# A change to a kernel

A Trainium2 kernel in raw Bass. Each change is traced through the code before it is run; then its result is given, and at the end why.

## The inputs

From the reference program:

~~~python
D_MODEL = 1024
BATCH = 1
SEQ = 1024
DEPTH = 2
SC_GROUPS = 8
SC_GROUP_DIM = 64
SC_WIDTH = SC_GROUPS * SC_GROUP_DIM
CONV_WIDTH = 3
ATT_HEADS = 8
HEAD_DIM = 64
IDX_HEADS = 4
IDX_DIM = 64
TOPK_MAX = 256
Q_BLOCK = 128
ROT_DIM = HEAD_DIM // 4
ROPE_THETA = 500000.0
IDX_SCALE = (IDX_HEADS * IDX_DIM) ** -0.5
ATT_SCALE = HEAD_DIM ** -0.5
SG_GROUPS = 8
SG_GROUP_DIM = 64
SG_WIDTH = SG_GROUPS * SG_GROUP_DIM
SG_CHUNK = 128
GLA_HEADS = 4
GLA_DK = 64
GLA_DV = 128
GLA_RANK = 16
GLA_CHUNK = 64
GATE_NORMALIZER = 16.0
D_FF = 2816
EPS = 1e-6
LN_EPS = 1e-5
N_EVEN = (DEPTH + 1) // 2
N_ODD = DEPTH // 2
EVEN_SIZES = (3 * SC_WIDTH, ATT_HEADS * HEAD_DIM, HEAD_DIM, HEAD_DIM, IDX_HEADS * IDX_DIM, IDX_DIM, IDX_HEADS)
EVEN_COLS = int(sum(EVEN_SIZES))
EVEN_SPLIT = tuple(int(c) for c in np.cumsum(EVEN_SIZES)[:-1])
EVEN_MIX = SC_WIDTH + ATT_HEADS * HEAD_DIM
ODD_COLS = int(sum(ODD_SIZES))
ODD_SPLIT = tuple(int(c) for c in np.cumsum(ODD_SIZES)[:-1])
def setup_inputs(seed: int = 0) -> dict:
    key = jax.random.key(seed)
    ks = iter(jax.random.split(key, 32))
    def nrm(shape, scale):
        return jax.random.normal(next(ks), shape, jnp.float32) * scale
    def gain(shape):
        return 1.0 + nrm(shape, 0.1)
    x = nrm((BATCH, SEQ, D_MODEL), 1.0)
    offsets = jax.random.randint(next(ks), (BATCH, 1), 0, 1024, dtype=jnp.int32)
    positions = jnp.arange(SEQ, dtype=jnp.int32)[None, :] + offsets
    return {
        'x': x,
        'positions': positions,
        'ev_norm': gain((N_EVEN, D_MODEL)),
        'ev_w_in': nrm((N_EVEN, D_MODEL, EVEN_COLS), D_MODEL ** -0.5),
        'sc_conv_w': nrm((N_EVEN, CONV_WIDTH, SC_WIDTH), CONV_WIDTH ** -0.5),
        'q_norm': gain((N_EVEN, HEAD_DIM)),
        'k_norm': gain((N_EVEN, HEAD_DIM)),
        'ev_w_out': nrm((N_EVEN, EVEN_MIX, D_MODEL), EVEN_MIX ** -0.5),
        'od_norm': gain((N_ODD, D_MODEL)),
        'od_w_in': nrm((N_ODD, D_MODEL, ODD_COLS), D_MODEL ** -0.5),
        'sg_ln_g': gain((N_ODD, SG_WIDTH)),
        'sg_ln_b': nrm((N_ODD, SG_WIDTH), 0.1),
        'sg_w': nrm((N_ODD, SG_GROUPS, SG_CHUNK, SG_CHUNK), SG_CHUNK ** -0.5),
        'sg_b': gain((N_ODD, SG_GROUPS, SG_CHUNK)),
        'gla_w_gate': nrm((N_ODD, GLA_RANK, GLA_HEADS * GLA_DK), GLA_RANK ** -0.5),
        'gla_b_gate': nrm((N_ODD, GLA_HEADS * GLA_DK), 0.1),
        'gla_o_norm': gain((N_ODD, GLA_DV)),
        'od_w_out': nrm((N_ODD, ODD_MIX, D_MODEL), ODD_MIX ** -0.5),
        'ffn_norm': gain((DEPTH, D_MODEL)),
        'ffn_w_up': nrm((DEPTH, D_MODEL, 2 * D_FF), D_MODEL ** -0.5),
        'ffn_conv_w': nrm((DEPTH, CONV_WIDTH, 2 * D_FF), CONV_WIDTH ** -0.5),
        'ffn_conv_b': nrm((DEPTH, 2 * D_FF), 0.01),
        'ffn_w_down': nrm((DEPTH, D_FF, D_MODEL), D_FF ** -0.5),
    }
def setup_inputs(seed=0):
    import zlib
    import numpy as np
    out = dict(_drawn_inputs(seed))
    spreads = {}
    factors = {'q_norm': 5.163, 'k_norm': 4.957, 'gla_b_gate': 4.522, 'ffn_conv_b': 6.054}
    for name, (base, spread) in spreads.items():
        noise = np.random.default_rng([zlib.crc32(name.encode()), seed]).standard_normal(out[name].shape)
        drawn = base * np.exp(spread * noise) if base else spread * noise
        out[name] = __import__('jax').numpy.asarray(drawn.astype(out[name].dtype))
    for name, factor in factors.items():
        out[name] = (out[name] * factor).astype(out[name].dtype)
    return out
~~~

## The kernel

This version passes the check below. Parts that the changes do not touch are left out, as marked.

~~~python
from contextlib import ExitStack
import concourse.bass as bass
from concourse import mybir
F32 = mybir.dt.float32
F16 = mybir.dt.float16
I32 = mybir.dt.int32
U8 = mybir.dt.uint8
ALU = mybir.AluOpType
ACT = mybir.ActivationFunctionType
AX_X = mybir.AxisListType.X
P = 128
D = 1024
T = 1024
KT = D // P
NB = T // P
HALF = 512
W_SCALE = 256.0
W_UNSCALE = 1.0 / W_SCALE
# ... lines 19 to 21 left out
HEADS, HD = 8, 64
# ... lines 23 to 28 left out
NH_NORM = HEADS + 1
# ... lines 30 to 40 left out
FT = D_FF // P
TM_STEPS = 5
# ... lines 43 to 48 left out
SEARCH = BY_DVE + BY_ACT
# ... lines 50 to 52 left out
VECTOR_MIX_BITS = [at + MIX_EVERY * i for at in (MIX_PROD, MIX_NEAR_TAP, MIX_FAR_TAP, MIX_SECOND, MIX_LOW) for i in range(4)]
SHARED = 2
LOW_AT_BIT = {2: 1, 3: 4, 4: 6, 5: 9, 6: 12, 7: 14, 8: 17, 9: 20, 10: 22, 11: 25}
SEARCH_BEGIN_STEPS = 12
SHARED_BY_DVE = [bit for bit in range(SEARCH_BITS) if bit not in VECTOR_MIX_BITS]
SIGN_BIT = -2 ** 31
# ... lines 59 to 66 stand in the diff
_n = 0
for _k, _v in VEC_ROWS.items():
    VEC_AT[_k] = _n
    _n += _v
NVEC = _n
POOL_NORMS = (1, 3)
def build(nc, t, out):
    ctx = ExitStack()
    with ctx:
# ... lines 76 to 82 left out
        xT = sb("xT", [P, KT, T])
# ... lines 84 to 87 left out
        work = sb("work", [P, 4, T])
# ... lines 89 to 99 left out
        arena_all = sb("arena", [P, A_FRONT + A_WORDS])
        arena = arena_all[:, A_FRONT:]
        def view(at, shape, dt=F32):
# ... lines 103 to 106 left out
            assert -A_FRONT <= at and at + words <= A_WORDS, (at, words)
            v = arena_all[:, A_FRONT + at:A_FRONT + at + words]
# ... lines 109 to 112 left out
            elif len(shape) == 3:
# ... lines 114 to 119 left out
        q_st = view(0, [HEADS, T], F16)
# ... lines 121 to 143 left out
        tw_raw = [stage[:, 0, 0:EV_TM], stage[:, 1, 0:EV_TM]] + [view(at, [EV_TM]) for at in TW_RAW[2:]]
# ... lines 145 to 150 left out
        mix_hi = view(13344, [KT, T], F16)
        mix_lo = view(17440, [KT, T], F16)
        att = view(21536, [2, T])
        score_negated = att[:, 1, 512:512 + P * (SHARED + 1)]
# ... lines 155 to 160 left out
        sums = small[:, 40:56].rearrange("p (b h) -> p b h", h=HEADS)
# ... lines 162 to 165 left out
        flag_rows = att.bitcast(U8).rearrange("p a b -> p (a b)"), work[:, 0:2, :].bitcast(U8).rearrange("p a b -> p (a b)")
# ... lines 167 to 237 left out
        w_parts, w_split, unit_done = sem("w_parts"), sem("w_split"), sem("unit_done")
# ... lines 239 to 243 left out
        tm_done, tm_copied, tm_step, rms9_ready = sem("tm_done"), sem("tm_copied"), sem("tm_step"), sem("rms9_ready")
# ... lines 245 to 248 left out
        early_added, EARLY0 = rope_act, 7
        early_copied, COPIED0 = rms9_ready, NB
        copy_added, COPY_ADDED0 = tm_high, NB
# ... lines 252 to 298 left out
        unit0, ring0 = {}, {}
# ... lines 300 to 314 left out
        GROUPS = [(0, 6), (6, 6), (12, 4), (16, 6)]
# ... lines 316 to 322 left out
        DOWN_AT = {(layer, g): 10 + layer * (20 + 8 * (len(GROUPS) - 1)) + 8 * g for layer in range(2) for g in range(len(GROUPS))}
        OD_AT = DOWN_AT[0, len(GROUPS) - 1] + 10
        X_ALL = DOWN_AT[1, len(GROUPS) - 1] + 10
        ITEMS = []
# ... lines 327 to 388 left out
        def raw_of(p, u):
# ... lines 390 to 392 left out
            at = n * (ITEMS[p][2] % 2) if n <= HALF else 0
            return stage[:, u, at:at + n]
        def raw_pair(p):
# ... lines 396 to 398 left out
            at = n * (ITEMS[p][2] % 2) if n <= HALF else 0
            return stage[:, :, at:at + n]
# ... lines 401 to 412 left out
        def diag_at(p, b, hh):
            at = 2 * (NB * p + b) + hh
            return vstat[:, at // NB, at % NB:at % NB + 1]
# ... lines 416 to 439 left out
        for b in range(NB):
            for h in range(HEADS):
                for s0 in range(0, b + 1, 4):
                    add_tile(b, h, s0, min(b + 1, s0 + 4))
                if h == OUT_AFTER and b >= 1:
                    add_tile(b - 1, None, 0, 4)
        add_tile(NB - 1, None, 0, 4)
        def score_banks(b, h):
# ... lines 448 to 453 stand in the diff
                dst = [m[:, 4:8, b * P:(b + 1) * P] for m in (mix_hi, mix_lo)]
            else:
                dst = [m[:, h % 2, s0 * P:s1 * P].rearrange("p (k m) -> p k m", m=P) for m in (pT_hi, pT_lo)]
            return dst, ps[:, bank, 0:(s1 - s0) * P].rearrange("p (k m) -> p k m", m=P)
# ... lines 458 to 471 left out
        def _(sp):
# ... lines 473 to 479 left out
            at = VEC_AT
# ... lines 481 to 487 left out
            ):
                sp.dma_start(vrows[at[name]:at[name] + VEC_ROWS[name], :], src).then_inc(vec_landed, 16)
# ... lines 490 to 514 left out
            def ffn_stream(layer):
# ... lines 516 to 525 left out
                sp.wait_ge(unit_done, ring0[("ev_out", "od_out")[layer]] + 1)
# ... lines 527 to 542 left out
                if layer == 0:
                    for n, (kind, i) in enumerate(WOVEN, unit0["down0c_and_tm"]):
# ... lines 545 to 548 left out
                        elif kind == "tm":
# ... lines 550 to 578 left out
        def _(pool):
# ... lines 580 to 592 left out
            G = nc.gpsimd
# ... lines 594 to 644 left out
            def split_ring(n, u, words, ring, low_at=None):
                s = u % 2
                split(n, s, stage[:, s, 0:words], w_scaled[:, 0:words], w_hi[:, s, 0:words], w_lo[:, s, 0:words], ring, low_at=low_at)
# ... lines 648 to 675 left out
            def su_first(layer, p):
# ... lines 677 to 686 left out
                G.tensor_tensor(sums_a[:, 0, :], up[:, 0, :], up[:, 1, :], ALU.add).then_inc(su_sum, 1)
# ... lines 688 to 724 left out
            def split_woven(down_words):
                for n, (kind, i) in enumerate(WOVEN, unit0["down0c_and_tm"]):
# ... lines 727 to 743 left out
                    else:
# ... lines 745 to 747 left out
                        ring = None if late else ring0["down0c"] + (i if kind == "down" else 6 + i)
                        split(n, s, stage[:, s, 0:words], w_scaled[:, 0:words], hi, lo, ring)
            def ffn_split(layer):
# ... lines 751 to 776 left out
                for m in range(KT):
                    split_ring(unit0["down1c"] + m, m, nf * P, ring0["down1c"] + m)
# ... lines 779 to 787 left out
            nc.gpsimd.tensor_copy(qk_gain[:, 0:HEADS * HD].rearrange("p (h d) -> p h d", d=HD),
                                  qk_raw[:, 0:HD].unsqueeze(1).broadcast_to([P, HEADS, HD])).then_inc(gain_made, 1)
            nc.gpsimd.tensor_copy(qk_gain[:, HEADS * HD:], qk_raw[:, HD:2 * HD]).then_inc(gain_made, 1)
# ... lines 791 to 797 left out
            def mixer_high(i):
                pool.wait_ge(a_f, i + 3)
                nc.gpsimd.tensor_scalar(mix_hi[:, i, :], work[:, 1, :], 1.0, 1.0, ALU.mult, ALU.mult).then_inc(a_hi, 1)
            for u in range(12):
                split_ring(unit0["ev_sc"] + u, u, 1024, ring0["ev_sc"] + u if u >= 2 else None, LOW_AT_BIT.get(u))
                if u >= 3 and u % 3 == 0:
                    mixer_tap(u // 3 - 1)
                if u >= 3 and u % 3 == 1:
                    mixer_high(u // 3 - 1)
            split_ring(unit0["ev_out_a"], 0, EARLY_KS * P, ring0["ev_out_a"])
            split_ring(unit0["ev_out_a"] + 1, 1, EARLY_KS * P, ring0["ev_out_a"] + 1)
            with pool.Fori(0, 1) as i:
# ... lines 810 to 824 stand in the diff
                pool.wait_ge(ranked, b - 1)
                nc.gpsimd.tensor_scalar(s, s, value, -PENALTY, ALU.is_le, ALU.mult).then_inc(pick_step, 1)
                pool.wait_ge(pick_step, 2 * (b - 2) + 1)
# ... lines 828 to 833 stand in the diff
            split_section("od_r_b", 2, 1, peeled=2)
            pool.wait_ge(wm_copied, 2)
            nc.gpsimd.affine_select(out=wmT, in_=wmT, compare_op=ALU.is_ge, fill=0.0, base=0,
                                    pattern=[[0, SG_GROUPS], [1, P]], channel_multiplier=-1).then_inc(wm_ready, 1)
            pool.wait_ge(odd_landed, 16 * 7)
# ... lines 839 to 847 left out
            for j in range(6):
# ... lines 849 to 852 left out
                if j == 2:
# ... lines 854 to 857 left out
                    pool.wait_ge(unit_done, ring0["od_out_a"])
# ... lines 859 to 866 left out
        def _(pe):
# ... lines 868 to 982 left out
            def ffn(layer):
# ... lines 984 to 1017 left out
                def down():
                    f0, nf = GROUPS[-1]
                    at = DOWN_AT[layer, len(GROUPS) - 1]
# ... lines 1021 to 1035 left out
                    pe.wait_ge(x_added, at + 2)
# ... lines 1037 to 1043 left out
                    with pe.Fori(0, 2) as i:
                        for mi in range(2):
                            pe.wait_ge(x_added, i * 2 + (at + 3 + mi))
# ... lines 1047 to 1108 left out
            def odd():
# ... lines 1110 to 1314 left out
                with pe.Fori(0, 2) as i:
                    for mi in range(2):
                        pe.wait_ge(x_added, i * 2 + (2 + OD_AT + 1 + mi))
                        pe.wait_ge(w_split, i * 2 + (unit0["od_out"] + 3 + mi))
                        three_pass(mi, 4, mix_hi, mix_lo, 4, pair(HEAD_PAIR[mi]), True, True).then_inc(unit_done, 1)
                tail_units(OD_AT, 4, (tail_hi, tail_lo), mix_hi, mix_lo, 4, HEAD_PAIR,
# ... lines 1321 to 1411 left out
            for n in range(12):
                pe.wait_ge((a_cg, a_prod, a_f)[n % 3], 1)
                if n >= 4:
                    i0, g0 = divmod(n - 4, 3)
                    pe.wait_ge((a_cg, a_prod, a_f)[g0], i0 + (2, 2, 3)[g0])
                pe.wait_ge(w_split, unit0["ev_sc"] + n + 1)
# ... lines 1418 to 1428 stand in the diff
                    for hf in range(2):
                        last = mm(early_pair(m)[:, hf * HALF:(hf + 1) * HALF], w, a[:, k, hf * HALF:(hf + 1) * HALF],
                                  start=(k == 0 and pss == 0), stop=(k == EARLY_KS - 1 and pss == 2))
                if k == EARLY_KS - 1:
                    last.then_inc(unit_done, 1)
            def early_unit(m):
                if m == 0:
                    pe.wait_ge(a_f, 5)
                elif m == 1:
                    pe.wait_ge(a_cg, 5)
                elif m == 2:
                    pe.wait_ge(a_prod, 5)
                else:
                    pe.wait_ge(early_added, EARLY0 + m - 2)
                pe.wait_ge(w_split, unit0["ev_out_a"] + m + 1)
                three_pass(m % 2, EARLY_KS, mix_hi, mix_lo, 0, early_pair(m), True, True).then_inc(unit_done, 1)
            def scores(n):
                b, h = divmod(n, HEADS)
                L = P * (b + 1)
# ... lines 1448 to 1454 stand in the diff
                        last = mm(dst[:, c:min(L, c + HALF)], q_st[:, h, b * P:(b + 1) * P],
                                  rows[:, c:min(L, c + HALF)], start=(rows is k_hh), stop=(rows is k_ll))
# ... lines 1457 to 1463 stand in the diff
                    pe.wait_ge(exp_done, HEADS * b + h + 1)
                for tile in head_tiles[b, h]:
                    _, _, bank, s0, s1 = tiles[tile]
                    if tile >= 3:
                        pe.wait_ge(p_lo, tile - 2)
                    for s in range(s0, s1):
                        src = o_tok[:, s * P:(s + 1) * P] if h is None else att[:, h % 2, s * P:(s + 1) * P]
                        last = tr(ps[:, bank, (s - s0) * P:(s - s0 + 1) * P], src, ident[:])
                    last.then_inc(p_turned, 1)
            def weigh(n):
                b, h = divmod(n, HEADS)
# ... lines 1475 to 1480 left out
                                  start=(s == 0 and pss == 0), stop=(s == b and pss == 2))
                last.then_inc(pv_done, 1)
            for m in range(EARLY_ALONE):
                early_unit(m)
# ... lines 1485 to 1491 stand in the diff
                b, h = divmod(n, HEADS)
                if n in EARLY_PIECES:
                    early_piece(*EARLY_PIECES[n])
                if n + 2 < HEADS * NB:
# ... lines 1496 to 1501 left out
            weigh(HEADS * NB - 2)
            weigh(HEADS * NB - 1)
            turn(NB - 1, None)
            pe.wait_ge(a_mix, 4)
            with pe.Fori(0, 3) as i:
                for mi in range(2):
                    pe.wait_ge(x_added, i * 2 + (EV_AT + 1 + mi))
                    pe.wait_ge(w_split, i * 2 + (unit0["ev_out"] + 1 + mi))
                    three_pass(mi, KT - EARLY_KS, mix_hi, mix_lo, EARLY_KS, pair(mi), True, True,
                               {4: (p_lo, len(tiles))} if mi == 0 else {}).then_inc(unit_done, 1)
            tail_units(EV_AT, KT - EARLY_KS, (tail_hi, tail_lo), mix_hi, mix_lo, EARLY_KS, (0, 1),
# ... lines 1513 to 1518 left out
        def _(act):
# ... lines 1520 to 1526 left out
            def square_tokens(b):
# ... lines 1528 to 1532 left out
                A(rms8[:, b:b + 1], rms8[:, b:b + 1], ACT.Sqrt, bias=eps[:, 0:1], scale=1.0 / D).then_inc(tok_rms, 1)
            def su_scale(layer, p):
                q = su_of(layer, p)
                act.wait_ge(su_landed, X0 + 32 * (q + 1))
                A(raw_pair(p), raw_pair(p), ACT.Copy, scale=W_SCALE).then_inc(su_scaled, 1)
            def scale_second(layer, u):
                q = su_of(layer, SECOND)
                act.wait_ge(su_landed, X0 + 32 * (q + 1))
                last = A(raw_of(SECOND, u), raw_of(SECOND, u), ACT.Copy, scale=W_SCALE)
                if u:
                    last.then_inc(su_scaled, 1)
            def first_raw_high(layer, u):
                q = su_of(layer, FIRST)
                act.wait_ge(su_scaled, X0 + q + 1)
                act.wait_ge(unit_done, ring0[f"up{layer}"])
# ... lines 1548 to 1554 left out
            def su_hi_raw(layer, p):
# ... lines 1556 to 1559 left out
                if p < 2:
                    act.wait_ge(unit_done, ring0[f"plain{layer}"] + 2 * p + 2)
# ... lines 1562 to 1572 left out
            def tw_high(k):
                act.wait_ge(x_landed[k], 32)
                A(tw_hi[:, k, :], tw_raw[k], ACT.Copy, scale=W_SCALE).then_inc(tw_hi_made, 1)
# ... lines 1576 to 1579 left out
            def first_high(m):
                hf, k = divmod(m, KT)
                act.wait_ge(hf_ready, m + 1)
                A(h_hi[:, k, hf * HALF:(hf + 1) * HALF], ps[:, 4 + m % 4, :], ACT.Copy,
                  scale=vec[:, VEC_AT["ev_norm"] + k:VEC_AT["ev_norm"] + k + 1]).then_inc(hhi_ready, 1)
# ... lines 1585 to 1605 left out
            def square(n, base, m, mi):
# ... lines 1607 to 1609 left out
                A(work[:, mi, :], xT[:, m, :], ACT.Square).then_inc(sq_ready, 1)
            def square_half(n, base, hf, mi):
                act.wait_ge(x_added, 2 + base + 7 + 2 * hf + mi)
                act.wait_ge(sq_added, sq_base(n) + 5 + mi)
                A(half_of(work[:, mi, :], hf), half_of(xT[:, 6 + mi, :], hf), ACT.Square).then_inc(sq_ready, 1)
            def root(n, hf):
                act.wait_ge(ssq_summed, 2 * (n - 1) + hf + 1)
                A(rms8[:, 4 * hf:4 * hf + 4], ps[:, 6, 4 * hf:4 * hf + 4], ACT.Sqrt, bias=eps[:, 0:1], scale=1.0 / D).then_inc(rms_ready, 1)
# ... lines 1618 to 1633 left out
            def tm_copy(b):
# ... lines 1635 to 1638 left out
                A(sq9[:], src[:, 0:NH_NORM * HD], ACT.Square, scale=W_UNSCALE)
                A(v_hi[:, b, :], src[:, V0:V0 + HD], ACT.Copy, scale=W_UNSCALE)
                A(iw_tok[:, b, :], src[:, IW0:IW0 + IH], ACT.Copy, scale=W_UNSCALE * IDX_SCALE)
                if b >= 2:
                    act.wait_ge(tm_low, b - 1)
                A(tm[:, b % 2, :], src[:, 0:EV_TM], ACT.Copy, scale=W_UNSCALE).then_inc(tm_copied, 1)
            def tm_rms(b):
                act.wait_ge(tm_step, TM_STEPS * b + 1)
                A(rms9[:, b % 2, 0:9], small[:, 16 * (b % 2):16 * (b % 2) + 9], ACT.Sqrt, bias=eps[:, 0:1],
                  scale=1.0 / HD).then_inc(rms9_ready, 1)
            def tm_hi(b):
# ... lines 1650 to 1653 left out
                q3 = tm[:, par, Q0:Q0 + HEADS * HD].rearrange("p (h d) -> p h d", d=HD)
# ... lines 1655 to 1688 left out
            def mixer_gate(i):
                act.wait_ge(unit_done, ring0["ev_sc"] + 3 * i + 1)
                if i >= 1:
                    act.wait_ge(a_prod, i + 1)
                A(work[:, 0, :], pair(3 * i % 4), ACT.Copy, scale=W_UNSCALE).then_inc(a_cg, 1)
            def mixer_last_tap():
                act.wait_ge(a_prod, 5)
                A(work[:, 2, :], work[:, 1, :], ACT.Copy,
                  scale=vec[:, VEC_AT["sc_conv"] + 11:VEC_AT["sc_conv"] + 12]).then_inc(a_tap, 1)
            def mixer_last_high():
                act.wait_ge(a_f, 6)
                A(mix_hi[:, 3, :], work[:, 1, :], ACT.Copy).then_inc(a_hi, 1)
# ... lines 1701 to 1704 left out
            for bit in range(SEARCH_BITS):
# ... lines 1706 to 1713 left out
                last.then_inc(act_counted, 1)
                if bit in MIX_GATE_BITS:
                    mixer_gate(MIX_GATE_BITS.index(bit))
                if bit == MIX_PROD + 3 * MIX_EVERY:
# ... lines 1718 to 1727 stand in the diff
                return last
            last_sign_sums(range(0, 2))
            copy_early(3)
            last_sign_sums(range(2, len(SEARCH))).then_inc(act_counted, 1)
            copy_early(4)
            mixer_last_high()
            copy_early(5)
            def evict(b, h):
                if h is not None and HEADS * b + h >= 2:
                    act.wait_ge(pv_done, HEADS * b + h - 1)
# ... lines 1738 to 1741 left out
            for n in range(HEADS * NB + 1):
                b, h = divmod(n, HEADS)
                if n < HEADS * NB:
                    act.wait_ge(masked_max, n + 1)
                    A(att[:, h % 2, 0:P * (b + 1)], att[:, h % 2, 0:P * (b + 1)], ACT.Exp, bias=low2[:, h % 2:h % 2 + 1], scale=-1.0,
                      accum_out=sums[:, b % 2, h:h + 1]).then_inc(exp_done, 1)
                if n >= 1:
                    b, h = divmod(n - 1, HEADS)
# ... lines 1750 to 1755 stand in the diff
                    for mi in range(2):
                        square(n, base, i * 2 + mi, mi)
                su_scale(n // 2, FIRST)
            residual_squares(EV_AT, 1)
            def ffn(layer):
                norm(1 + 2 * layer, (EV_AT, OD_AT)[layer])
                c0 = FT * layer
                def top_high(n, op):
                    act.wait_ge(t_made, X0 + 5 * layer + n)
                    act.wait_ge(su_read, X0 + su_of(layer, FIRST) + 1)
                    at = (8, 0, 12, 4)[op]
                    hi = top_hi[:, op] if op < 3 else b_of(h_hi, 0, 1)
                    A(hi, plain_h[:, at:at + 4, :], ACT.Copy).then_inc(t_hi, 1)
                def tap2(f, g):
                    s = bank_set(f)
                    if f < 3:
                        act.wait_ge(unit_done, ring0[f"up{layer}"] + 2 * f + g + 1)
                    if f < 2:
                        act.wait_ge(hid_done, 2 + c0)
                    else:
                        if g:
                            act.wait_ge(hid_f, c0 + f - 1)
                        elif blocked(f - 2):
# ... lines 1779 to 1783 left out
                    A(work[:, 2 * s + g, :], pair(2 * s + g), ACT.Identity, bias=fvec[:, layer, f + (6 + g) * FT:f + (6 + g) * FT + 1],
                      scale=fvec[:, layer, f + (4 + g) * FT:f + (4 + g) * FT + 1]).then_inc(tap2_done, 1)
# ... lines 1786 to 1793 left out
                def highs(f):
# ... lines 1795 to 1798 left out
                    elif f % 2 == 0:
# ... lines 1800 to 1844 left out
                act.wait_ge(unit_done, ring0[f"plain{layer}"] + 4)
# ... lines 1846 to 1870 left out
            def odd():
                norm(2, DOWN_AT[0, len(GROUPS) - 1])
                def gate_silu(i):
                    act.wait_ge(unit_done, ring0[f"od_r_{'ab'[i // 2]}"] + i % 2 + 1)
                    A((r01, r23)[i // 2][:, i % 2, :], pair(i % 2), ACT.Silu, scale=W_UNSCALE).then_inc(go_silu, 1)
# ... lines 1876 to 1880 left out
                def tm(b, par, b1):
# ... lines 1882 to 1885 left out
                    A(gv[:, bass.ds(b, 1), :].rearrange("p a c -> p (a c)"), ps[:, 2 * par + 1, :], ACT.Copy,
                      scale=W_UNSCALE).then_inc(otm_copied, 1)
# ... lines 1888 to 1896 left out
                A(vstat[:, 3, :], vstat[:, 2, :], ACT.Sqrt, bias=eps[:, 1:2], scale=1.0 / SG).then_inc(ln_rms, 1)
                gate_silu(2)
                gate_silu(3)
                G = 1.0 / GATE_NORM
                act.wait_ge(glr_done, 1)
                A(glr, ps[0:RANK, 6:8, :].rearrange("p a b -> p (a b)"), ACT.Copy, scale=W_UNSCALE).then_inc(glr_copied, 1)
                for p in range(2):
# ... lines 1904 to 1906 left out
                    A(work[:, 2 + p, :], work[:, 2 + p, :], ACT.Exp, scale=-1.0).then_inc(z_exp, 1)
                    act.wait_ge(z_exp, 3 * p + 2)
                    A(work[:, 2 + p, :], work[:, 2 + p, :], ACT.Ln, bias=ones[:, 0:1]).then_inc(z_exp, 1)
                def gate_exps(p):
                    act.wait_ge(dk_diff, p + 1)
                    A(work[:, 2 + p, :], work[:, 2 + p, :], ACT.Exp, scale=G).then_inc(dk_exp, 1)
                    if p == 0:
                        A(qb[0], cum[0], ACT.Exp, scale=G).then_inc(q_exp, 1)
                    A(chunk_decay[:, p, :], cum[p].rearrange("p (n c) -> p n c", c=GC)[:, :, GC - 1], ACT.Exp,
                      scale=G).then_inc(decay_ready, 1)
                for i in range(4):
# ... lines 1918 to 1920 left out
                    act.wait_ge(unit_done, ring0["od_u"] + i + 1)
                    if i >= 1:
                        act.wait_ge(sg_f, i)
                    A(work[:, 0, :], pair(i % 2), ACT.Gelu, scale=W_UNSCALE).then_inc(u_gelu, 1)
                    act.wait_ge(sg_f, i + 1)
                    A(mix_hi[:, i, :], work[:, 1, :], ACT.Copy).then_inc(sg_hi, 1)
                def copy_unit(name, i, dst, scale):
                    act.wait_ge(unit_done, ring0[name] + i + 1)
                    A(dst, pair((0, 3)[i % 2]), ACT.Copy, scale=scale).then_inc(kq_copied, 1)
                def level_exp(n):
                    act.wait_ge(lv_diff, n + 1)
                    A(work[:, n % 2, :], work[:, n % 2, :], ACT.Exp, scale=G).then_inc(lv_exp, 1)
                def level_high(n):
                    act.wait_ge(lv_ready, {1: 3, 2: 2}.get(n, n + 1))
# ... lines 1935 to 1951 left out
                A(qb[1], cum[1], ACT.Exp, scale=G).then_inc(q_exp, 1)
# ... lines 1953 to 1987 left out
                def square_out(h):
# ... lines 1989 to 1995 left out
                    A(gla_rms[:, h, :], gla_rms[:, h, :], ACT.Sqrt, bias=eps[:, 0:1], scale=1.0 / DV).then_inc(go_rms, 1)
                def hi_out(h):
                    act.wait_ge(go_f, h + 1)
                    A(mix_hi[:, 4 + h, :], o_f[:, h, :], ACT.Copy).then_inc(go_hi, 1)
# ... lines 2000 to 2009 left out
            def tile_high(i):
# ... lines 2011 to 2013 left out
                A(otw_hi[:, i, :], stage[:, n % 2, :], ACT.Copy, scale=W_SCALE).then_inc(w_parts, 1)
# ... lines 2015 to 2025 left out
        def _(dve):
# ... lines 2027 to 2074 left out
            def conv_vectors():
                dve.wait_ge(vec_turned, 2)
                for layer in range(2):
                    src = ps[:, 4, layer * 176:(layer + 1) * 176]
                    V.tensor_scalar(fvec[:, layer, 0:6 * FT], src[:, 0:6 * FT], W_UNSCALE, None, ALU.mult).then_inc(dve_filled, 1)
                    last = V.tensor_copy(fvec[:, layer, 6 * FT:8 * FT], src[:, 6 * FT:8 * FT])
                last.then_inc(vec_ready, 1)
            def add_square(n, m, src):
                dve.wait_ge(sq_ready, m + (sq_base(n) + 1))
                dve.wait_ge(sq_added, m + sq_base(n))
                V.tensor_tensor(ssq, ssq, work[:, src, :], ALU.add).then_inc(sq_added, 1)
            def add_square_half(n, mi, hf):
                dve.wait_ge(sq_ready, sq_base(n) + 7 + 2 * hf + mi)
                dve.wait_ge(sq_added, sq_base(n) + 6 + 2 * hf + mi)
                V.tensor_tensor(half_of(ssq, hf), half_of(ssq, hf), half_of(work[:, mi, :], hf), ALU.add).then_inc(sq_added, 1)
            def add_tile_half(name, pr, mi, hf):
                dve.wait_ge(unit_done, ring0[name] + 7 + 2 * hf + mi)
                V.scalar_tensor_tensor(out=half_of(xT[:, 6 + mi, :], hf), in0=half_of(pair(pr), hf), scalar=W_UNSCALE,
                                       in1=half_of(xT[:, 6 + mi, :], hf), op0=ALU.mult, op1=ALU.add).then_inc(x_added, 1)
# ... lines 2094 to 2096 left out
            def norm(n, gain, name, pairs):
# ... lines 2098 to 2116 left out
                at = 2 if n == 2 else 3
# ... lines 2118 to 2171 left out
            def tm_sum(b):
                dve.wait_ge(tm_copied, b + 1)
                V.tensor_reduce(small[:, 16 * (b % 2):16 * (b % 2) + 9], sq9[:].rearrange("p (h d) -> p h d", d=HD), AX_X,
                                ALU.add).then_inc(tm_step, 1)
            def tm_rotate(b):
                cur = tm[:, b % 2, :]
                at = [TM_STEPS * b + 1]
                def st(ins):
                    ins.then_inc(tm_step, 1)
                    at[0] = at[0] + 1
                    dve.wait_ge(tm_step, at[0])
# ... lines 2183 to 2214 left out
            def add_index(b, *heads):
                L = P * (b + 1)
                for h in heads:
# ... lines 2218 to 2222 left out
                    else:
                        dve.wait_ge(idx_added, n)
                        V.scalar_tensor_tensor(out=score[b][:], in0=relu_buf[:, n % 2, 0:L], scalar=iw_tok[:, b, h:h + 1],
                                               in1=score[b][:], op0=ALU.mult, op1=ALU.add).then_inc(idx_added, 1)
# ... lines 2227 to 2349 left out
            def resolve_room():
# ... lines 2351 to 2354 left out
                ts_(V.tensor_scalar(srch[:, S_COUNT, allc], srch[:, S_COUNT, allc], -PENALTY, TOPK * PENALTY, ALU.mult,
                                    ALU.add))
# ... lines 2357 to 2359 left out
            def rank_scan(b, part, parts):
                c, at, end = SEARCH.index(b), P * (b + 1) * part // parts, P * (b + 1) * (part + 1) // parts
                if part == 0 and b >= 4:
                    dve.wait_ge(picked, b - 3)
                ins = V.tensor_tensor_scan(work[:, b % 2, at:end], equal_row[:, at:end],
                                           srch[:, S_COUNT, c:c + 1].broadcast_to([P, end - at]),
                                           work[:, b % 2, at - 1:at] if part else 0.0, ALU.add, ALU.min)
# ... lines 2367 to 2374 left out
            def mixer_prod(i):
                dve.wait_ge(unit_done, ring0["ev_sc"] + 3 * i + 2)
# ... lines 2377 to 2379 left out
                V.scalar_tensor_tensor(out=work[:, 1, :], in0=pair((3 * i + 1) % 4), scalar=W_UNSCALE, in1=work[:, 0, :],
                                       op0=ALU.mult, op1=ALU.mult).then_inc(a_prod, 1)
            def mixer_tap(i, j):
# ... lines 2383 to 2387 left out
                V.scalar_tensor_tensor(out=work[:, 2, s:], in0=work[:, 1, 0:T - s], scalar=vec[:, tap + 4 * j + i:tap + 4 * j + i + 1],
                                       in1=work[:, 2, s:], op0=ALU.mult, op1=ALU.add).then_inc(a_step, 1)
            def mixer_second(i):
                dve.wait_ge(a_step, 2 * i + 2)
                dve.wait_ge(unit_done, ring0["ev_sc"] + 3 * i + 3)
                V.scalar_tensor_tensor(out=work[:, 1, :], in0=pair((3 * i + 2) % 4), scalar=W_UNSCALE, in1=work[:, 2, :],
                                       op0=ALU.mult, op1=ALU.mult).then_inc(a_f, 1)
            def mixer_low(i):
                dve.wait_ge(a_hi, i + 1)
                V.tensor_tensor(mix_lo[:, i, :], work[:, 1, :], mix_hi[:, i, :], ALU.subtract).then_inc(a_mix, 1)
            def add_early(m):
                dve.wait_ge(unit_done, ring0["ev_out_a"] + m + 1)
                V.scalar_tensor_tensor(out=xT[:, m, :], in0=early_pair(m), scalar=W_UNSCALE, in1=xT[:, m, :],
                                       op0=ALU.mult, op1=ALU.add).then_inc(early_added, 1)
            def mixer_part(bit):
                for at, operation in ((MIX_PROD, mixer_prod), (MIX_NEAR_TAP, lambda i: mixer_tap(i, 1)),
                                      (MIX_FAR_TAP, lambda i: mixer_tap(i, 0)), (MIX_SECOND, mixer_second), (MIX_LOW, mixer_low)):
                    i, r = divmod(bit - at, MIX_EVERY)
# ... lines 2406 to 2412 left out
            def output(b):
                dve.wait_ge(exp_done, HEADS * (b + 1))
                V.reciprocal(sums[:, b % 2, :], sums[:, b % 2, :]).then_inc(mask_ready, 1)
                dve.wait_ge(mask_ready, b + 1)
                dve.wait_ge(pv_done, HEADS * (b + 1))
                V.tensor_tensor(o_tok[:].rearrange("p (h d) -> p h d", d=HD), ps[:, 6, :].rearrange("p (h d) -> p h d", d=HD),
                                sums[:, b % 2, :].unsqueeze(2).broadcast_to([P, HEADS, HD]), ALU.mult).then_inc(o_ready, 1)
            def attend(n0, n1):
                for n in range(n0, n1):
                    b, h = divmod(n, HEADS)
                    if n < HEADS * NB:
# ... lines 2424 to 2427 left out
                        if n >= 2:
                            dve.wait_ge(p_turned, head_tiles[divmod(n - 2, HEADS)][-1] + 1)
                        V.tensor_tensor_reduce(att[:, h % 2, 0:L], score_banks(b, h)[:, 0:L], score[b][:], -ATT_SCALE,
                                               -CAUSAL_FILL, ALU.add, ALU.min, low2[:, h % 2:h % 2 + 1]).then_inc(masked_max, 1)
                    if n >= 2:
                        b1, h1 = divmod(n - 2, HEADS)
# ... lines 2434 to 2450 left out
            add_early(0)
            resolve_limits()
            add_early(1)
            count_part(S_TRY, 0)
            add_early(2)
            mixer_second(3)
            count_part(S_TRY, 1)
# ... lines 2458 to 2477 stand in the diff
                    V.scalar_tensor_tensor(out=xT[:, m, :], in0=pair(pair0 + step * mi), scalar=W_UNSCALE, in1=xT[:, m, :],
                                           op0=ALU.mult, op1=ALU.add).then_inc(x_added, 1)
                with dve.Fori(0, 3) as i:
                    for mi in range(2):
                        add_tile(i * 2 + mi, mi)
                        if n is not None:
                            add_square(n, i * 2 + mi, mi)
            dve.wait_ge(pv_done, HEADS * NB)
# ... lines 2486 to 2488 left out
            def ffn(layer):
                norm(1 + 2 * layer, VEC_AT["ffn_norm"] + 8 * layer, ("ev_out", "od_out")[layer], ((0, 1), HEAD_PAIR)[layer])
                c0 = FT * layer
                n11, n21, n12, n22 = (plain_h[:, at:at + 4, :] for at in (0, 4, 8, 12))
# ... lines 2493 to 2495 left out
                def top_sum(n):
                    out_, a, b, op = ((n22, n22, n12, ALU.subtract), (n12, n12, n11, ALU.subtract),
                                      (n11, n22, n11, ALU.add), (n21, n21, n11, ALU.subtract))[n]
# ... lines 2499 to 2501 left out
                def cross(p, step):
# ... lines 2503 to 2511 left out
                    V.tensor_tensor(out_, a, b, ALU.add).then_inc(cross_step, 1)
                def conv(f, taps=None):
                    for g in taps or ((0, 1) if f < 3 else (1, 0)):
# ... lines 2515 to 2517 left out
                        for j in (1, 0):
                            t0, tap = 2 - j, f + (2 * j + g) * FT
                            V.scalar_tensor_tensor(out=acc[:, t0:], in0=y[:, 0:T - t0], scalar=fvec[:, layer, tap:tap + 1],
                                                   in1=acc[:, t0:], op0=ALU.mult,
                                                   op1=ALU.add).then_inc(conv_step if j else conv_done, 1)
# ... lines 2523 to 2529 left out
                def low(f, op, src, last=False, two=False):
# ... lines 2531 to 2537 left out
                    elif f % 2 and op in (B21, T2):
# ... lines 2539 to 2553 left out
                def chain_end(f):
                    at = 4 * bank_set(f)
                    x, z, y, v = (ps[:, at + b, :] for b in range(4))
# ... lines 2557 to 2560 left out
                    elif f % 2:
                        low(f, B21, ps[:, at + 2:at + 4, :], two=True)
# ... lines 2563 to 2571 left out
                    elif not late(f):
# ... lines 2573 to 2577 left out
                def add_tiles(p, u):
# ... lines 2579 to 2582 left out
                    V.scalar_tensor_tensor(out=xT[:, m, :], in0=pair(2 * bank_of(p) + u), scalar=W_UNSCALE, in1=xT[:, m, :],
                                           op0=ALU.mult, op1=ALU.add).then_inc(x_added, 1)
# ... lines 2585 to 2643 left out
            def odd():
# ... lines 2645 to 2660 left out
                for b in range(NB):
# ... lines 2662 to 2664 left out
                    V.tensor_tensor(vv[:, b, :], vv[:, b, :], ln_b, ALU.add).then_inc(vv_ready, 1)
# ... lines 2666 to 2669 left out
                for p in range(2):
                    gb = vec[:, VEC_AT["gate_b"] + p:VEC_AT["gate_b"] + p + 1]
                    dve.wait_ge(z_done, p + 1)
                    V.tensor_scalar(cum[p], pair(2 + p), gb, 0.0, ALU.add, ALU.min).then_inc(z_abs, 1)
                dve.wait_ge(keep_step, 2)
                for p in range(2):
# ... lines 2676 to 2678 left out
                    V.tensor_tensor_scan(cum[p], keep, cum[p], 0.0, ALU.mult, ALU.add).then_inc(cum_ready, 1)
# ... lines 2680 to 2683 left out
                for i in range(4):
# ... lines 2685 to 2687 left out
                    V.tensor_tensor(work[:, 1, :].rearrange("p (c t) -> p c t", t=P),
                                    pair(2 + i % 2).rearrange("p (c t) -> p c t", t=P),
                                    sg_bias[:, i, :].unsqueeze(1).broadcast_to([P, NB, P]), ALU.add).then_inc(sg_step, 1)
# ... lines 2691 to 2694 left out
                    V.tensor_tensor(mix_lo[:, i, :], work[:, 1, :], mix_hi[:, i, :], ALU.subtract).then_inc(sg_mix, 1)
                def states(p):
# ... lines 2697 to 2699 left out
                    for n in range(NCH - 1):
                        dve.wait_ge(state_step, NCH * p + n + 1)
                        V.scalar_tensor_tensor(out=state[:, p, n + 1, :], in0=state[:, p, n, :], scalar=chunk_decay[:, p, n:n + 1],
                                               in1=pair(2 * p + n % 2)[:, n // 2 * P:(n // 2 + 1) * P],
                                               op0=ALU.mult, op1=ALU.add).then_inc(state_step, 1)
# ... lines 2705 to 2768 left out
                def add_half(j):
                    dve.wait_ge(unit_done, ring0["od_out_a"] + j + 1)
                    V.scalar_tensor_tensor(out=xT[:, 2 + j, :], in0=pair(1 + 2 * (j % 2)), scalar=W_UNSCALE, in1=xT[:, 2 + j, :],
                                           op0=ALU.mult, op1=ALU.add).then_inc(half_added, 1)
# ... lines 2773 to 2801 left out
                def low_out(h):
                    dve.wait_ge(go_hi, h + 1)
                    dve.wait_ge(go_done, 2 * (h // 2) + 2)
                    V.tensor_tensor(mix_lo[:, 4 + h, :], o_f[:, h, :], mix_hi[:, 4 + h, :], ALU.subtract).then_inc(go_mix, 1)
# ... lines 2806 to 2856 left out
~~~

## The check

Each version is built for the chip and then run in the instruction-level simulator with its race detector on. The run must end, and the outputs must be finite and agree with the reference within bounds. A version can fail by a data race, a semaphore race, a deadlock, NaN or inf, wrong values, a read of memory that it has not written, or a refusal by the build. The simulator fills memory that was never written with NaN and refuses most reads of bytes that still belong to an earlier tile.

## Change 1, to the kernel above

~~~diff
--- before.py
+++ after.py
@@ -59,8 +59,11 @@
 EARLY_KS = 3
 EARLY_ALONE = 6
 EARLY_BY_VECTOR = 3
-COPY_ROWS = {3: 3, 4: 0, 5: 3}
-EARLY_PIECES = {2 + 2 * i: (EARLY_ALONE + i // EARLY_KS, i % EARLY_KS) for i in range((8 - EARLY_ALONE) * EARLY_KS)}
+EARLY_COPIED = 8
+COPIES_IN_WORK = (3, 5)
+PIECES_AT = {6: 2, 7: 10}
+COPIES_AT = {6: 8, 7: 14}
+EARLY_PIECES = {n + k: (m, k) for m, n in PIECES_AT.items() for k in range(EARLY_KS)}
 OUT_AFTER = 4
 VEC_ROWS = {"ev_norm": 8, "od_norm": 8, "ffn_norm": 16, "sc_conv": 12, "gate_b": 2, "o_norm": 1}
 VEC_AT = {}
@@ -448,6 +451,14 @@
             return ps[:, 2 + h % 2, :] if b < 4 else pair(h % 2)
         def early_pair(m):
             return pair(m % 3 if m < EARLY_ALONE else 0)
+        def early_copy(m):
+            return in_halves(work[:, 3, :]) if m in COPIES_IN_WORK else att[:, :, HALF:]
+        def early_copies(m):
+            return COPIED0 + m - EARLY_BY_VECTOR
+        def copies_added(m):
+            return COPY_ADDED0 + m - EARLY_BY_VECTOR
+        def in_halves(ap):
+            return ap.rearrange("p (a c) -> p a c", a=2)
         def turned_parts(tile):
             b, h, bank, s0, s1 = tiles[tile]
             if h is None:
@@ -810,15 +821,12 @@
                 for u in range(2):
                     split_ring(unit0["ev_out_a"] + 2 + u + i * 2, u, EARLY_KS * P, ring0["ev_out_a"] + 2 + u + i * 2)
             def add_copied(m):
-                pool.wait_ge(early_copied, COPIED0 + m - EARLY_BY_VECTOR + 1)
-                nc.gpsimd.tensor_tensor(xT[:, m, :], xT[:, m, :], work[:, COPY_ROWS[m], :], ALU.add).then_inc(copy_added, 1)
-            split_ring(unit0["ev_out_a"] + 4, 0, EARLY_KS * P, ring0["ev_out_a"] + 4)
-            split_ring(unit0["ev_out_a"] + 5, 1, EARLY_KS * P, ring0["ev_out_a"] + 5)
+                pool.wait_ge(early_copied, early_copies(m) + 1)
+                nc.gpsimd.tensor_tensor(in_halves(xT[:, m, :]), in_halves(xT[:, m, :]), early_copy(m), ALU.add).then_inc(copy_added, 1)
+            split_ring(unit0["ev_out_a"] + 4, 4, EARLY_KS * P, ring0["ev_out_a"] + 4)
+            split_ring(unit0["ev_out_a"] + 5, 5, EARLY_KS * P, ring0["ev_out_a"] + 5)
             add_copied(3)
-            split_ring(unit0["ev_out_a"] + 6, 0, EARLY_KS * P, ring0["ev_out_a"] + 6)
-            add_copied(4)
-            split_ring(unit0["ev_out_a"] + 7, 1, EARLY_KS * P, ring0["ev_out_a"] + 7)
-            add_copied(5)
+            split_ring(unit0["ev_out_a"] + 6, 6, EARLY_KS * P, ring0["ev_out_a"] + 6)
             for b in range(2, NB):
                 c, L = SEARCH.index(b), P * (b + 1)
                 s, value, capped = score[b], srch[:, S_BACK, c:c + 1], work[:, b % 2, :]
@@ -828,6 +836,13 @@
                 nc.gpsimd.tensor_tensor(s, s, capped[:, 0:L], ALU.add).then_inc(pick_step, 1)
                 pool.wait_ge(pick_step, 2 * (b - 2) + 2)
                 nc.gpsimd.tensor_tensor(s[:, 1:L], s[:, 1:L], capped[:, 0:L - 1], ALU.subtract).then_inc(picked, 1)
+                if b == 2:
+                    split_ring(unit0["ev_out_a"] + 7, 7, EARLY_KS * P, ring0["ev_out_a"] + 7)
+                    add_copied(4)
+                    add_copied(5)
+                    add_copied(6)
+                elif b == 3:
+                    add_copied(7)
             split_section("ev_out", 2, 3, words=lambda u: (KT - EARLY_KS) * P)
             split_tail("ev_out", 6, (KT - EARLY_KS) * P)
             ffn_split(0)
@@ -1418,11 +1433,8 @@
                 three_pass(n % 2, 8, h_hi, h_lo, 0, pair(n % 4), True, True).then_inc(unit_done, 1)
             pe.wait_ge(a_mix, EARLY_KS)
             def early_piece(m, k):
-                if k == 0 and m == EARLY_ALONE:
-                    pe.wait_ge(early_copied, COPIED0 + 1)
-                elif k == 0:
-                    pe.wait_ge(early_added, EARLY0 + EARLY_BY_VECTOR + m - EARLY_ALONE)
                 if k == 0:
+                    pe.wait_ge(early_copied, early_copies(3 if m == EARLY_ALONE else m - 1) + 1)
                     pe.wait_ge(w_split, unit0["ev_out_a"] + m + 1)
                 wh, wl = (k_of(w[:, m % 2, :], EARLY_KS)[:, k, :] for w in (w_hi, w_lo))
                 for pss, (w, a) in enumerate(((wh, mix_hi), (wh, mix_lo), (wl, mix_hi))):
@@ -1448,7 +1460,7 @@
                 if n >= 2:
                     pe.wait_ge(masked_max, n - 1)
                 if n == 4 * HEADS:
-                    pe.wait_ge(early_added, EARLY0 + KT - EARLY_ALONE + EARLY_BY_VECTOR)
+                    pe.wait_ge(early_copied, early_copies(EARLY_COPIED))
                 dst = score_banks(b, h)
                 for c in range(0, L, HALF):
                     for rows in (k_hh, k_ll):
@@ -1457,7 +1469,7 @@
                 last.then_inc(s_done, 1)
             def turn(b, h):
                 if b == 0 and h == 0:
-                    pe.wait_ge(early_copied, COPIED0 + 3)
+                    pe.wait_ge(early_copied, early_copies(5) + 1)
                 if h is None:
                     pe.wait_ge(o_ready, b + 1)
                 else:
@@ -1485,7 +1497,7 @@
             pe.wait_ge(a_cg, 5)
             pe.wait_ge(a_prod, 5)
             pe.wait_ge(a_f, 6)
-            pe.wait_ge(early_copied, COPIED0 + 2)
+            pe.wait_ge(early_copied, early_copies(4) + 1)
             scores(0)
             scores(1)
             for n in range(HEADS * NB):
@@ -1718,10 +1730,11 @@
                     mixer_last_tap()
             act.wait_ge(cand_ready, 2 * SEARCH_BITS + 2)
             def copy_early(m):
-                if m - EARLY_BY_VECTOR >= 2:
-                    act.wait_ge(copy_added, COPY_ADDED0 + m - EARLY_BY_VECTOR - 1)
+                reused = [i for i in range(EARLY_BY_VECTOR, m) if (i in COPIES_IN_WORK) == (m in COPIES_IN_WORK)]
+                if reused:
+                    act.wait_ge(copy_added, copies_added(reused[-1]) + 1)
                 act.wait_ge(unit_done, ring0["ev_out_a"] + m + 1)
-                A(work[:, COPY_ROWS[m], :], early_pair(m), ACT.Copy, scale=W_UNSCALE).then_inc(early_copied, 1)
+                A(early_copy(m), in_halves(early_pair(m)), ACT.Copy, scale=W_UNSCALE).then_inc(early_copied, 1)
             def last_sign_sums(columns):
                 for c in columns:
                     last = A(last_signs[c], score[SEARCH[c]][:], ACT.Sign, bias=srch[:, S_V, c:c + 1], accum_out=srch[:, S_CAND, c:c + 1])
@@ -1750,6 +1763,9 @@
                     evict(b, h)
                     if h == OUT_AFTER and b >= 1:
                         evict(b - 1, None)
+                for m, at in COPIES_AT.items():
+                    if n == at:
+                        copy_early(m)
             evict(NB - 1, None)
             def residual_squares(base, n):
                 with act.Fori(0, 3) as i:
@@ -2458,20 +2474,19 @@
             resolve_take()
             attend(0, 2)
             resolve_room()
-            dve.wait_ge(copy_added, COPY_ADDED0 + 2)
             rank(2)
             for n in range(2, HEADS * NB + 2):
                 attend(n, n + 1)
                 if n == 5:
                     mixer_low(3)
-                    dve.wait_ge(copy_added, COPY_ADDED0 + 3)
-                m, k = EARLY_PIECES.get(n - 1, (0, 0))
-                if k == EARLY_KS - 1:
-                    add_early(m)
+                if n == HEADS + 1:
+                    dve.wait_ge(copy_added, copies_added(COPIES_IN_WORK[-1]) + 1)
+                if n == 4 * HEADS - 1:
+                    dve.wait_ge(copy_added, copies_added(EARLY_COPIED))
             V.memset(small[:, 59:60], 0.0).then_inc(x_added, 2)
             output(NB - 1)
             evict(NB - 1, None)
-            dve.wait_ge(early_added, EARLY0 + KT - EARLY_ALONE + EARLY_BY_VECTOR)
+            dve.wait_ge(early_added, EARLY0 + EARLY_BY_VECTOR)
             def residual(name, n, pair0=0, step=1):
                 def add_tile(m, mi):
                     dve.wait_ge(unit_done, m + (ring0[name] + 1))
~~~

### Trace

1. The hunks, in order.
 - Constants: `COPY_ROWS` goes. `EARLY_COPIED = 8`, `COPIES_IN_WORK = (3, 5)`, `PIECES_AT = {6: 2, 7: 10}` and `COPIES_AT = {6: 8, 7: 14}` come in, and `EARLY_PIECES` is rebuilt.
 - Helpers: `early_copy` (work row 3, or the upper halves of `att`), `early_copies`, `copies_added`, `in_halves`.
 - Pool: `add_copied` uses the new views. `u` becomes 4, 5, 6. Adds 4, 5, 6 and split 7 follow the pick of block 2, and add 7 follows block 3.
 - PE: `early_piece`, `scores` at n = 32, `turn(0, 0)` and the wait before `scores(0)` all wait on `early_copied`.
 - ACT: `copy_early` gets a new reuse wait and destination, and copies 6 and 7 run inside the attention loop.
 - DVE: the wait before `rank(2)` goes, the n == 5 wait goes, `add_early` for 6 and 7 goes, waits come in at n = 9 and n = 31, and the last `early_added` wait is lowered.

2. Semaphore arithmetic. `COPIED0 = NB` = 8, which `tm_rms` supplies with one increment per block. Copies 3, 4, 5, 6, 7 take `early_copied` to 9, 10, 11, 12, 13. `early_copies(3) + 1` = 9, `early_copies(4) + 1` = 10 and `early_copies(5) + 1` = 11 equal the three old constants. `early_copies(8)` = 13 is the total. Adds 3 to 7 likewise take `copy_added` from 8 to 13. ACT copies in the order 3, 4, 5, 6, 7 and Pool adds in that order, so each value has one meaning.

3. `early_added` starts at 7 and DVE adds m = 0, 1, 2, which gives 10. The remaining waits are `EARLY0 + m - 2` for m = 3, 4, 5, that is 8, 9, 10, and the final `EARLY0 + EARLY_BY_VECTOR` = 10. All are reachable.

4. PE pieces: n = 2, 3, 4 carry unit 6 and n = 10, 11, 12 carry unit 7, both in `pair(0)`. Can unit 6 overwrite unit 3 in that pair? `k == 0` waits for 9, which is copy 3 read out. Unit 7 waits `early_copies(6) + 1` = 12, which is copy 6 read out. Scores for b < 4 use `ps[:, 2 + h % 2, :]`, banks 2 and 3. From b = 4 they use `pair(h % 2)`, and `if n == 4 * HEADS:` waits for 13. The banks are handed over in order.

5. Weight slots: `s = u % 2` gives the same slot for 4, 5, 6, 7 as the old 0, 1, 0, 1. The ring argument stays `ring0["ev_out_a"] + 7`, and unit 7 waits `w_split` for its own split. Moving that split does not change its place among the splits.

6. Can copy 6 deadlock? ACT at n = 8 runs the exp (masked_max 9, from `scores(8)` in PE trip 6), then the evictions, then `copy_early(6)`. `reused` = [4], so it waits `copy_added` 10. Unit 6 finished in PE trip 4. Pool's add 4 needs the block 2 pick, whose `ranked` is 1 after `rank(2)`, and split 7. Neither needs ACT past n = 8. PE trip 10 then finds 12.

7. Copy 7: ACT at n = 14 needs masked_max 15, from `scores(14)` in PE trip 12, after `early_piece(7, 2)` of that trip. `reused` = [4, 6], so it waits 12, which Pool's add 6 gives before block 3. The exp of n = 14 precedes the copy, so PE's `turn(14)` is not held back by it.

8. DVE waits: after `attend(9, 10)` it waits `copies_added(5) + 1` = 11, adds 3, 4, 5. Copies 4 and 5 precede the attention loop on ACT, so no later DVE work is needed. After `attend(31, 32)` it waits 13; add 7 needs copy 7 and the pick of block 3. Could a hidden `rank_scan` wait close a cycle? `dve.wait_ge(picked, b - 3)` makes rank 5 wait for pick 3, which now follows add 6 and so ACT trip 8. Rank 6 waits for pick 4, which follows add 7 and so ACT trip 14. Where ranks 5 and 6 sit in the schedule is left out. Their scores serve n = 40 and n = 48, so neither needs to run before trip 14, and no cycle follows from printed lines.

9. Upper halves of `att` in attention. `attend` writes `att[:, h % 2, 0:L]` with L = 128(b+1); at b = 3, L = 512, exactly up to `HALF`. Exp and turn use the same range or less. The first wider write is n = 32, L = 640, and DVE has waited 13 by then, so Pool has read copy 7. Copies 6 and 7 reuse the half only after adds 4 and 6. These accesses close.

10. Copy 4 into `att` while the search finishes. `score_negated = att[:, 1, 512:...]` and `flag_rows` over `att` share those bytes. ACT waits `cand_ready` at `2 * SEARCH_BITS + 2` first, and `unit_done` for unit 4, which waits `early_added` 9, after `add_early(1)`. Everything DVE completed for those signals is ordered before. What remains concurrent is `count_part(S_TRY, 0)` and `count_part(S_TRY, 1)`. Does either write flags in bytes 2048 to 4095 or 6144 to 8191 of `att`? Flags are one byte wide, so one row of at most 1024 flags at the start would stay below byte 2048, while flags packed for all blocks would not. The bodies of `count_part` and `last_signs` are left out, so this stays open; no printed line shows a collision.

11. Work rows. The old copy 4 lay in row 0, which `rank(2)` writes through `work[:, b % 2, ...]`; that is why DVE waited before it. Copy 4 now lies in `att`, and row 3 is neither row 0 nor row 1, so the removed wait has no printed access left to guard. Copy 5 enters row 3 after `copies_added(3) + 1` = 9, add 3 complete. Row 3 stays live until add 5, and DVE now waits for that after n = 9 rather than n = 5. Any row 3 writer between those trips is left out; of the work rows, the printed rank and pick lines write rows 0 and 1 only, and the printed mixer lines rows 0 to 2.

12. Residual stream: Pool writes `xT` rows 3 to 7 and DVE rows 0 to 2. DVE has waited 13 before `residual` touches any row, and ACT squares after `x_added`, so the dropped `add_early(6)` and `add_early(7)` are replaced by ordered adds with the same `W_UNSCALE`, applied in the copy.

13. Operands: ACT reads PSUM fp32 as [P, 2, 512] and writes SBUF [P, 2, 512] fp32. Pool reads and writes SBUF only, as the Trainium skill requires because GpSimd cannot access PSUM. Each later dimension steps inside a partition. `in_halves` splits a contiguous 1024, so halves match in both views. No allocation grows.

14. Weighing: every semaphore target is reachable and every bank and row handover printed is ordered. The riskiest new access is copy 4 into the upper half of `att` beside the last counts. It is closed against the bit search by the `cand_ready` wait and left open only against unseen flag extents. Next is row 3 living longer, covered by the n = 9 wait. The forecast is a pass, with a data race in `att` as the main alternative.

Verdict before the run: it passes the check (chance of passing: 64 in 100).

### Result

The version failed with a data race.

~~~text
RaceCondition: Single-core race (core 0)
WRITE(arena) without proper synchronization with prior op WRITE(arena) which is DVE instruction #539, but this WRITE is only synchronized with DVE instructions through #533.
Prior Instruction I-18661 : DVE TensorScalarPtr out=[dt.uint8@arena_set+98432:[[104576, 128], [1, 768]], dt.float32@srch_set+19:[[72, 128], [1, 1]]] in=[dt.float32@arena_set+13216:[[26144, 128], [1, 768]], dt.float32@srch_set+59:[[72, 128], [1, 1]]] op0=AluOpType.is_ge reverse0=False op1=AluOpType.add reverse1=False apply_transpose=False is_tensor_scalar_addr=False is_scalar_tensor_tensor=False is_tensor_tensor_scan=False negate_second_output=False 
Current Instruction I-15116 : ACT Activation wait:S[unit_done]>=17 out=[dt.float32@arena_set+24608:[[26144, 128], [1024, 2], [1, 512]]] in=[dt.float32@ps_set+1024:[[4096, 128], [1, 1024]], 0, 0.00390625, 0] func=ActivationFunctionType.Copy  update:S[rms9_ready]++1
~~~

## Trying a fix

Step 10 left this open. ACT #15116 waits `unit_done` 17, so it is `copy_early(4)`. Its output at word 24608 is byte 98432, byte 2048 of `att`. DVE #539 writes 768 one-byte flags from that byte. Unit 4 waits `early_added` 9, from `add_early(1)`, likely #533; the flag write is therefore likely in one of the two following `count_part` calls. The branch of `early_copy` that returns `att[:, :, HALF:]` set it off. ACT needs a signal from after both counts. `masked_max` comes too late: `scores(0)` waits for copy 4. `mixer_second(3)` can signal it through `a_f` 6 once moved behind `count_part(S_TRY, 1)`. Copies 3 and 5 use work row 3, and copies 6 and 7 follow later `masked_max` waits, so only copy 4 needs this.

~~~diff
--- before.py
+++ after.py
@@ -1743,4 +1743,5 @@
             copy_early(3)
             last_sign_sums(range(2, len(SEARCH))).then_inc(act_counted, 1)
+            act.wait_ge(a_f, 6)
             copy_early(4)
             mixer_last_high()
@@ -2470,6 +2471,6 @@
             count_part(S_TRY, 0)
             add_early(2)
+            count_part(S_TRY, 1)
             mixer_second(3)
-            count_part(S_TRY, 1)
             resolve_take()
             attend(0, 2)
~~~

The increment of `a_f` to 6 now follows both counts on DVE, and copy 4 waits for it. No cycle shows: both sign sums precede the wait on ACT, and `scores(0)` already waited for `a_f` 6. The moved product must outlive the counts for `mixer_low(3)` in the old order, so they should not touch its row. Unseen writers of `att` or work row 3, in `resolve_take` or later ranks, are the main remaining risk. Chance of passing: 73 in 100.

The patched version passed the check.

The moved signal orders both counts before copy 4. The pass shows that the detector finds no race left and that the new wait closes no cycle. `resolve_take`, whose body is left out, is still not ordered before copy 4; for it only the pass speaks. The patched version was not run on a chip. It cures the fault and keeps the new buffer, but gives up copy 4's overlap with the counts and `mixer_second(3)`. That the flag write lay in a `count_part` call was inferred, since the body of `count_part` is left out. Moving `add_early(2)` behind the counts and waiting for `early_added` 10 could be another place, but it was not run.

## Why change 1 failed

The Trainium skill's architecture page gives the deciding rule: engines run in parallel and synchronise only through semaphores, so a wait covers DVE's work up to its increment and not what DVE issues later. Before the change, `COPY_ROWS` sent copy 4 to `work` row 0, away from the flags in `att`. On a chip, flags landing after the copy could corrupt the words that Pool adds into `xT`.

The trace in hindsight. Step 10 reached the exact place. It asked whether `count_part(S_TRY, 0)` or part 1 writes flags in bytes 2048 to 4095, saw that both remain concurrent with copy 4, and left the question open. Its list of what remains concurrent was also too short: `resolve_take` follows the counts on DVE, and nothing printed orders it against copy 4. Step 14 then forecast a pass over an access that no printed line ordered.

The printed `flag_rows` flattens all of `att` to uint8, 8192 bytes per partition, while one block has at most 1024 flags. A view that wide speaks for flags placed beyond one row. The `cand_ready` wait covers the bit search but not counts issued after `add_early(1)`, where copy 4's `unit_done` wait ends. The patched version supplies the missing order with `a_f` 6.

The counts in steps 2, 4 and 6 hold on recount: `early_copied` goes from 9 to 13, and copy 6 brings it to 12.

To carry over. When a copy is moved into a buffer that another engine also views as scratch, take the whole byte extent of that view as live unless the lines that use it show less, and check that the copy's waits reach the last earlier scratch write that overlaps it, not just an earlier instruction of the same engine.
